# Prompt attention regrouped into multi-block units, with the second transpose set placed inside a GEMM and the last attention overlapped with the gate GEMMs

A Trainium2 kernel in Tile, reviewed for correctness before it was run.

## The reference

~~~python
import math
import functools
import jax
import jax.numpy as jnp
from jax import lax
import numpy as np
D_MODEL = 1024
BATCH = 1
SEQ = 1024
DEPTH = 1
DEC_BATCH = 8
DEC_SEQ = 1
PAST_LEN = 256
PAGE_SIZE = 128
HEAD_DIM = 64
HPG = 4
GROUPS = ((128, 1), (512, 4), (2048, 16))
N_HEADS = len(GROUPS) * HPG
ATTN_W = N_HEADS * HEAD_DIM
ATTN_OUT_W = HPG * HEAD_DIM
D_CONV = D_MODEL
CONV_K = 31
D_FF = int(math.ceil(8 * D_MODEL / 3 / 256)) * 256
D_PLE = 256
N_BUCKETS = 32
MAX_DIST = 2048
BLK = 128
EPS = 1e-6
NEG = -1e30
SCALE = HEAD_DIM ** -0.5
IN_SPLITS = (ATTN_W, 2 * ATTN_W, 3 * ATTN_W, 3 * ATTN_W + 2 * D_CONV)
IN_W = 3 * ATTN_W + 2 * D_CONV + 2 * D_MODEL
kernel_name = 'hybrid_dilated_attn_conformer_conv_decoder_step'
def t5_bucket(dist):
    dist = np.asarray(dist).astype(np.int32)
    max_exact = N_BUCKETS // 2
    d = np.maximum(dist, 1).astype(np.float32)
    large = max_exact + np.floor(np.log(d / max_exact) / np.log(MAX_DIST / max_exact)
                                 * (N_BUCKETS - max_exact)).astype(np.int32)
    large = np.minimum(large, N_BUCKETS - 1)
    return np.where(dist < max_exact, dist, large).astype(np.int32)
def rms_norm(x, g):
    xf = x.astype(jnp.float32)
    y = xf * lax.rsqrt(jnp.mean(xf * xf, axis=-1, keepdims=True) + EPS)
    return (y * g.astype(jnp.float32)).astype(x.dtype)
def layer_norm(x, g, b):
    xf = x.astype(jnp.float32)
    mu = jnp.mean(xf, axis=-1, keepdims=True)
    xc = xf - mu
    y = xc * lax.rsqrt(jnp.mean(xc * xc, axis=-1, keepdims=True) + EPS)
    return (y * g.astype(jnp.float32) + b.astype(jnp.float32)).astype(x.dtype)
def band_dilated_attention(q, k, v, table_g, dil, n_back):
    B, S, H, Dh = q.shape
    L = S // dil
    nb = -(-L // BLK)
    Lp = nb * BLK
    def to_blocks(a):
        a = a.reshape(B, L, dil, H, Dh)
        a = jnp.pad(a, ((0, 0), (0, Lp - L), (0, 0), (0, 0), (0, 0)))
        return a.reshape(B, nb, BLK, dil, H, Dh)
    def with_prev(a):
        prev = jnp.pad(a[:, :-1], ((0, 0), (1, 0), (0, 0), (0, 0), (0, 0), (0, 0)))
        return jnp.concatenate([prev, a], axis=2)
    qb = to_blocks(q)
    kw = with_prev(to_blocks(k))
    vw = with_prev(to_blocks(v))
    qq = np.arange(BLK)[:, None]
    kk = np.arange(2 * BLK)[None, :]
    j = qq + BLK - kk
    band = (j >= 0) & (j <= n_back)
    valid = band[None] & ((np.arange(nb)[:, None, None] > 0) | (kk[None] >= BLK))
    bias = jnp.transpose(table_g[t5_bucket(np.clip(j, 0, n_back) * dil)], (2, 0, 1)).astype(jnp.float32)
    s = jnp.einsum('bnqrhd,bnkrhd->bnrhqk', qb, kw, preferred_element_type=jnp.float32) * SCALE + bias
    s = jnp.where(valid[None, :, None, None], s, NEG)
    lse = jax.nn.logsumexp(s, axis=-1)
    pr = jnp.exp(s - lse[..., None])
    o = jnp.einsum('bnrhqk,bnkrhd->bnqrhd', pr, vw.astype(jnp.float32))
    o = o.reshape(B, Lp, dil, H, Dh)[:, :L].reshape(B, S, H, Dh)
    lse = jnp.transpose(lse, (0, 1, 4, 2, 3)).reshape(B, Lp, dil, H)[:, :L].reshape(B, S, H)
    return o, lse
def gathered_dilated_attention(q, k_all, v_all, table_g, dil, n_back):
    T = q.shape[1]
    hist = k_all.shape[1] - T
    j = np.arange(n_back + 1)
    idx = hist + np.arange(T)[:, None] - j[None, :] * dil
    valid = idx >= 0
    idx = np.maximum(idx, 0)
    kg = k_all[:, idx]
    vg = v_all[:, idx]
    bias = jnp.transpose(table_g[t5_bucket(j * dil)]).astype(jnp.float32)
    s = jnp.einsum('bthd,btjhd->bthj', q, kg, preferred_element_type=jnp.float32) * SCALE + bias[None, None]
    s = jnp.where(valid[None, :, None, :], s, NEG)
    lse = jax.nn.logsumexp(s, axis=-1)
    pr = jnp.exp(s - lse[..., None])
    o = jnp.einsum('bthj,btjhd->bthd', pr, vg.astype(jnp.float32))
    return o, lse
def combine_groups(outs, lses):
    w = jax.nn.softmax(jnp.stack(lses, axis=0), axis=0)
    return jnp.einsum('gbth,gbthd->bthd', w, jnp.stack(outs, axis=0))
def prompt_attention(q, k, v, rel_bias):
    S = q.shape[1]
    outs, lses, bufs = [], [], []
    for g, (win, dil) in enumerate(GROUPS):
        hs = slice(g * HPG, (g + 1) * HPG)
        o, lse = band_dilated_attention(q[:, :, hs], k[:, :, hs], v[:, :, hs], rel_bias[:, hs], dil, win // dil)
        outs.append(o)
        lses.append(lse)
        keep = min(win, S)
        bufs.append(jnp.stack([k[:, S - keep:, hs], v[:, S - keep:, hs]], axis=2))
    return combine_groups(outs, lses), bufs
def sample_attention(q, k, v, rel_bias, kv_caches):
    outs, lses, bufs = [], [], []
    for g, (win, dil) in enumerate(GROUPS):
        hs = slice(g * HPG, (g + 1) * HPG)
        hist = kv_caches[g]
        Lg = hist.shape[1]
        k_all = jnp.concatenate([hist[:, :, 0], k[:, :, hs].astype(hist.dtype)], axis=1)
        v_all = jnp.concatenate([hist[:, :, 1], v[:, :, hs].astype(hist.dtype)], axis=1)
        o, lse = gathered_dilated_attention(q[:, :, hs], k_all, v_all, rel_bias[:, hs], dil, win // dil)
        outs.append(o)
        lses.append(lse)
        n = k_all.shape[1]
        bufs.append(jnp.stack([k_all[:, n - Lg:], v_all[:, n - Lg:]], axis=2))
    return combine_groups(outs, lses), bufs
def conformer_conv(u, hist, conv_w, conv_b, ln_g, ln_b, w_conv_out):
    a, gte = jnp.split(u, 2, axis=-1)
    z = a * jax.nn.sigmoid(gte)
    zc = jnp.concatenate([hist.astype(z.dtype), z], axis=1)
    y = lax.conv_general_dilated(zc, conv_w[:, None, :].astype(z.dtype), window_strides=(1,),
                                 padding='VALID', dimension_numbers=('NWC', 'WIO', 'NWC'),
                                 feature_group_count=D_CONV) + conv_b
    y = layer_norm(y, ln_g, ln_b)
    y = y * jax.nn.sigmoid(y)
    return y @ w_conv_out, zc[:, zc.shape[1] - (CONV_K - 1):]
def decoder_layer(x, p, attn_fn, conv_hist, norm_mix_pre, w_in, conv_w, conv_b, conv_ln_g, conv_ln_b,
                  w_conv_out, w_attn_out, w_out, norm_mix_post, norm_ffn_pre, w_ffn_in, w_ffn_out,
                  norm_ffn_post, ple_norm, w_ple_gate, w_ple_proj):
    B, T, _ = x.shape
    h = rms_norm(x, norm_mix_pre)
    q, k, v, u, gates = jnp.split(h @ w_in, IN_SPLITS, axis=-1)
    q = q.reshape(B, T, N_HEADS, HEAD_DIM)
    k = k.reshape(B, T, N_HEADS, HEAD_DIM)
    v = v.reshape(B, T, N_HEADS, HEAD_DIM)
    o, kv_bufs = attn_fn(q, k, v)
    a = o.reshape(B, T, ATTN_OUT_W).astype(x.dtype) @ w_attn_out
    c, conv_tail = conformer_conv(u, conv_hist, conv_w, conv_b, conv_ln_g, conv_ln_b, w_conv_out)
    g = jax.nn.sigmoid(gates).reshape(B, T, 2, D_MODEL)
    mix = (g[:, :, 0] * a + g[:, :, 1] * c) @ w_out
    x = x + rms_norm(mix, norm_mix_post)
    h2 = rms_norm(x, norm_ffn_pre)
    gg, uu = jnp.split(h2 @ w_ffn_in, 2, axis=-1)
    f = (jax.nn.silu(gg) * uu) @ w_ffn_out
    x = x + rms_norm(f, norm_ffn_post)
    x = x + jax.nn.sigmoid(rms_norm(x, ple_norm) @ w_ple_gate) * (p @ w_ple_proj)
    return x, kv_bufs, conv_tail
def setup_inputs(seed: int = 0) -> dict:
    key = jax.random.key(seed)
    ks = jax.random.split(key, 32)
    f32 = jnp.float32
    def nrm(k, shape, scale):
        return scale * jax.random.normal(k, shape, f32)
    def gain(k, shape):
        return 1.0 + 0.05 * jax.random.normal(k, shape, f32)
    cl = [min(w, PAST_LEN) for (w, _) in GROUPS]
    return {
        'x_prompt': nrm(ks[0], (BATCH, SEQ, D_MODEL), 1.0),
        'x_sample': nrm(ks[1], (DEC_BATCH, DEC_SEQ, D_MODEL), 1.0),
        'p_prompt': nrm(ks[2], (DEPTH, BATCH, SEQ, D_PLE), 1.0),
        'p_sample': nrm(ks[3], (DEPTH, DEC_BATCH, DEC_SEQ, D_PLE), 1.0),
        'cache_kv_w128': nrm(ks[4], (DEPTH, DEC_BATCH, cl[0], 2, HPG, HEAD_DIM), 1.0),
        'cache_kv_w512': nrm(ks[5], (DEPTH, DEC_BATCH, cl[1], 2, HPG, HEAD_DIM), 1.0),
        'cache_kv_w2048': nrm(ks[6], (DEPTH, DEC_BATCH, cl[2], 2, HPG, HEAD_DIM), 1.0),
        'state_conv': nrm(ks[7], (DEPTH, DEC_BATCH, CONV_K - 1, D_CONV), 0.5),
        'rel_bias': nrm(ks[8], (N_BUCKETS, N_HEADS), 0.5),
        'norm_mix_pre': gain(ks[9], (DEPTH, D_MODEL)),
        'w_in': nrm(ks[10], (DEPTH, D_MODEL, IN_W), D_MODEL ** -0.5),
        'conv_w': nrm(ks[11], (DEPTH, CONV_K, D_CONV), CONV_K ** -0.5),
        'conv_b': nrm(ks[12], (DEPTH, D_CONV), 0.02),
        'conv_ln_g': gain(ks[13], (DEPTH, D_CONV)),
        'conv_ln_b': nrm(ks[14], (DEPTH, D_CONV), 0.02),
        'w_conv_out': nrm(ks[15], (DEPTH, D_CONV, D_MODEL), D_CONV ** -0.5),
        'w_attn_out': nrm(ks[16], (DEPTH, ATTN_OUT_W, D_MODEL), ATTN_OUT_W ** -0.5),
        'w_out': nrm(ks[17], (DEPTH, D_MODEL, D_MODEL), D_MODEL ** -0.5),
        'norm_mix_post': gain(ks[18], (DEPTH, D_MODEL)),
        'norm_ffn_pre': gain(ks[19], (DEPTH, D_MODEL)),
        'w_ffn_in': nrm(ks[20], (DEPTH, D_MODEL, 2 * D_FF), D_MODEL ** -0.5),
        'w_ffn_out': nrm(ks[21], (DEPTH, D_FF, D_MODEL), D_FF ** -0.5),
        'norm_ffn_post': gain(ks[22], (DEPTH, D_MODEL)),
        'ple_norm': gain(ks[23], (DEPTH, D_MODEL)),
        'w_ple_gate': nrm(ks[24], (DEPTH, D_MODEL, D_MODEL), D_MODEL ** -0.5),
        'w_ple_proj': nrm(ks[25], (DEPTH, D_PLE, D_MODEL), D_PLE ** -0.5),
    }
def reference(x_prompt, x_sample, p_prompt, p_sample, cache_kv_w128, cache_kv_w512, cache_kv_w2048,
              state_conv, rel_bias, norm_mix_pre, w_in, conv_w, conv_b, conv_ln_g, conv_ln_b, w_conv_out,
              w_attn_out, w_out, norm_mix_post, norm_ffn_pre, w_ffn_in, w_ffn_out, norm_ffn_post,
              ple_norm, w_ple_gate, w_ple_proj):
    caches = (cache_kv_w128, cache_kv_w512, cache_kv_w2048)
    yp, ys = x_prompt, x_sample
    kvp = [[] for _ in GROUPS]
    kvs = [[] for _ in GROUPS]
    convp, convs = [], []
    for i in range(DEPTH):
        lw = (norm_mix_pre[i], w_in[i], conv_w[i], conv_b[i], conv_ln_g[i], conv_ln_b[i], w_conv_out[i],
              w_attn_out[i], w_out[i], norm_mix_post[i], norm_ffn_pre[i], w_ffn_in[i], w_ffn_out[i],
              norm_ffn_post[i], ple_norm[i], w_ple_gate[i], w_ple_proj[i])
        prompt_fn = functools.partial(prompt_attention, rel_bias=rel_bias)
        sample_fn = functools.partial(sample_attention, rel_bias=rel_bias, kv_caches=[c[i] for c in caches])
        zero_hist = jnp.zeros((yp.shape[0], CONV_K - 1, D_CONV), yp.dtype)
        yp, bp, cp = decoder_layer(yp, p_prompt[i], prompt_fn, zero_hist, *lw)
        ys, bs, cs = decoder_layer(ys, p_sample[i], sample_fn, state_conv[i], *lw)
        for g in range(len(GROUPS)):
            kvp[g].append(bp[g])
            kvs[g].append(bs[g])
        convp.append(cp)
        convs.append(cs)
    kv128_p = jnp.stack(kvp[0], axis=0)
    kv512_p = jnp.stack(kvp[1], axis=0)
    kv2048_p = jnp.stack(kvp[2], axis=0)
    conv_p = jnp.stack(convp, axis=0)
    kv128_s = jnp.stack(kvs[0], axis=0)
    kv512_s = jnp.stack(kvs[1], axis=0)
    kv2048_s = jnp.stack(kvs[2], axis=0)
    conv_s = jnp.stack(convs, axis=0)
    return (yp, ys, kv128_p, kv512_p, kv2048_p, conv_p, kv128_s, kv512_s, kv2048_s, conv_s)
_drawn_inputs = setup_inputs
def setup_inputs(seed=0):
    import zlib
    import numpy as np
    out = dict(_drawn_inputs(seed))
    spreads = {}
    factors = {'conv_ln_b': 3.47, 'ple_norm': 23.245}
    for name, (base, spread) in spreads.items():
        noise = np.random.default_rng([zlib.crc32(name.encode()), seed]).standard_normal(out[name].shape)
        drawn = base * np.exp(spread * noise) if base else spread * noise
        out[name] = jnp.asarray(drawn.astype(out[name].dtype))
    for name, factor in factors.items():
        out[name] = (out[name] * factor).astype(out[name].dtype)
    return out
~~~

## The kernel before

This version passed the check below.

Parts that the change does not touch are left out, as marked.

~~~python
from collections import deque
from contextlib import ExitStack
import numpy as np
import concourse.bass as bass
import concourse.tile as tile
from concourse import mybir
from concourse._compat import with_exitstack
from concourse.masks import make_identity
F32 = mybir.dt.float32
F32R = mybir.dt.float32r
AF = mybir.ActivationFunctionType
ALU = mybir.AluOpType
AX = mybir.AxisListType
P = 128
S = 1024
NS = 8
T = S + NS
D = 1024
KT = D // P
DFF = 2816
EPS = 1e-6
NEG = -1e30
GROUPS = ((128, 1), (512, 4), (2048, 16))
CH = ((0, 384), (384, 384), (768, 264))
CW = 384
SLOT = 1032
NSLOT = 43
NRAW = 3
BUD = 2.95
RATE = 0.74
DONE = 0
CYCLES = [x for i in range(6) for x in (("t", i), ("u", i + 2))]
QC = ((0, 258), (258, 258), (516, 258), (774, 258))
LC = ((0, 344), (344, 344), (688, 344))
QN = 258
NH = DFF // P
CLASSIC = 3
NPG = 4
MID = 5
MT0 = ["m", "O"]
GT0 = ["g", "S0", "g", "S1", "g", "PT"]
LQ = 4
LAG = 2
TL = 2
TP = 2
HID = (4, 4, 3, 5, 6)
@with_exitstack
def decoder_step(ctx: ExitStack, tc: tile.TileContext, ins, outs):
    nc = tc.nc
    PSUM = bass.MemoryType.PSUM
    def pool(name, bufs, space=None):
        if space is None:
            return ctx.enter_context(tc.tile_pool(name=name, bufs=bufs))
        return ctx.enter_context(tc.tile_pool(name=name, bufs=bufs, space=space))
# ... lines 55 to 63 left out
    uid = [0]
    def nm(s):
        uid[0] += 1
        return f"{s}_{uid[0]}"
    def act(s, dt=F32):
        return actp.tile([P, SLOT], dt, tag="act", name=nm(s))
    def sc(s, shape=(P, 512)):
        return scp.tile(list(shape), F32, tag="sc", name=nm(s))
    def rl(s):
        return rlp.tile([P, CW], F32, tag="rl", name=nm(s))
    gtags = deque(["g"])
    def bank():
        gtags.rotate(-1)
        t = gtags[-1]
        return (psg if t == "g" else psa).tile([P, 512], F32, tag=t, name=nm("g"))
    ALLM = ["m", "S0", "S1", "PT", "O"]
    mtags = deque(ALLM)
    def misc():
        nonlocal mtags
        mtags.rotate(-1)
        return psa.tile([P, 512], F32, tag=mtags[-1], name=nm("m"))
    pinned = [False]
    class Engine:
        def __init__(self, eng):
            self.eng = eng
        def __getattr__(self, name):
# ... lines 90 to 94 left out
    V, A, G, SY = (Engine(e) for e in (nc.vector, nc.scalar, nc.gpsimd, nc.sync))
    TE = nc.tensor
# ... lines 97 to 105 left out
    def scratch(name, shape):
        return dram.tile(list(shape), F32, name=name)
# ... lines 108 to 113 left out
    d_bias = scratch("d_bias", (P, 4, SLOT))
    d_sbias = [scratch(f"d_sbias{g}", (NS, n, 4)) for g, n in enumerate((128, 64, 16))]
    d_qkv = scratch("d_qkv", (3, NS, 16, 768))
    ident = const.tile([P, P], F32, name="ident")
    make_identity(nc, ident)
    onesD = const.tile([P, 1], F32, name="onesD")
    V.memset(onesD, 1.0 / D)
    mhalf = const.tile([P, 4], F32, name="mhalf")
    V.memset(mhalf, -0.5)
    mhalf2 = const.tile([P, 4], F32, name="mhalf2")
    ysp = const.tile([P, KT, NS], F32, name="ysp")
    taps = const.tile([P, KT, 31], F32, name="taps")
    vecs = const.tile([P, 8, KT], F32, name="vecs")
    NMs = [const.tile([P, 32], F32, name=f"nm{g}") for g in range(3)]
    Ls = [const.tile([P, 32], F32, name=f"l{g}") for g in range(3)]
    osm = const.tile([P, 2, NS], F32, name="osm")
    cc = const.tile([P, 44], F32, name="cc")
# ... lines 131 to 133 left out
    w_emitted = [0, 0]
    def w_cols(w, c0, nk=KT):
        wq.append((w[c0 // P], nk))
        return len(wq) - 1
    def w_rows(w, k):
        wq.append((w[k * P:(k + 1) * P, :].rearrange("p (f m) -> p f m", m=P), 8))
        return len(wq) - 1
    raws = {}
    def load_weight():
        j = w_emitted[0]
        src, n = wq[j]
        r = rawp.tile([P, 8 * P], F32, tag="raw", name=nm("raw"))
        SY.dma_start(r[:, :n * P].rearrange("p (k m) -> p k m", m=P), src)
        raws[j] = r
        w_emitted[0] += 1
    def fetch(j):
        assert w_emitted[1] == j
        while w_emitted[0] < min(j + NRAW, len(wq)):
            load_weight()
        w_emitted[1] += 1
        return raws.pop(j)
    def ensure(i):
        i = min(i, len(wq) - 1)
        while w_emitted[1] <= i:
            while w_emitted[0] < min(w_emitted[1] + NRAW, len(wq)):
                load_weight()
            j = w_emitted[1]
            r, n = raws.pop(j), wq[j][1]
            hi, lo = act("wh", F32R), act("wl", F32R)
            A.activation(hi[:, :n * P], r[:, :n * P], AF.Copy)
            V.tensor_sub(lo[:, :n * P], r[:, :n * P], hi[:, :n * P].bitcast(F32))
            wt[j] = tuple(x[:, :n * P].rearrange("p (k m) -> p k m", m=P) for x in (hi, lo))
            w_emitted[1] += 1
    def W(i):
        return wt[i]
    bg = deque()
    credit = [0]
    def pump(us):
        credit[0] += us
        while credit[0] > 0 and bg:
            try:
                credit[0] -= next(bg[0]) or 1.0
            except StopIteration:
                bg.popleft()
        if not bg:
            credit[0] = 0
    chains, later = deque(), deque()
    def tick(us):
        if chains:
            ch = chains[0]
            ch[1] += us * RATE
            while ch[1] > 0:
                try:
                    ch[1] -= next(ch[0])
                except StopIteration:
                    chains.popleft()
                    break
    def finish(key):
        while any(ch[2] == key for ch in chains):
            tick(5)
    def drain_bg():
        pump(10 ** 9)
    def rng(c):
        return c if isinstance(c, tuple) else CH[c]
    def mm3(ps, n, hi_w, lo_w, xh, xl, first, last):
        TE.matmul(ps, hi_w, xh, start=first, stop=False)
        TE.matmul(ps, hi_w, xl, start=False, stop=False)
        TE.matmul(ps, lo_w, xh, start=False, stop=last)
    def gemm_bank(wi, xs, c, nk=KT, mid=None):
        t0, n = rng(c)
        ps = bank()
        sp = W(wi)
        for k in range(nk):
            if k == MID and mid is not None:
                mid()
            xh, xl = xs[k]
            mm3(ps[:, :n], n, sp[0][:, k], sp[1][:, k],
                xh[:, t0:t0 + n], xl[:, t0:t0 + n], k == 0, k == nk - 1)
        while later:
            later.popleft()()
        return ps
    def gemm_bank_rows(wis, f, xs, c):
        t0, n = rng(c)
        ps = bank()
        nk = len(wis)
        for k in range(nk):
            xh, xl = xs[k]
            sp = W(wis[k])
            mm3(ps[:, :n], n, sp[0][:, f], sp[1][:, f],
                xh[:, t0:t0 + n], xl[:, t0:t0 + n], k == 0, k == nk - 1)
        return ps
    def split_to(src, hi, lo, c):
        t0, n = rng(c)
        A.activation(hi[:, t0:t0 + n], src, AF.Copy)
        V.tensor_sub(lo[:, t0:t0 + n], src, hi[:, t0:t0 + n].bitcast(F32))
    def tok_blocks(c):
        n = rng(c)[1]
        return [(b, b * P, min(P, n - b * P)) for b in range((n + P - 1) // P)]
    def token_rstd(acc, c):
        ps = misc()
        for b, o, n in tok_blocks(c):
            TE.transpose(ps[:n, o:o + P], acc[:, o:o + n], ident)
        cs = colp.tile([P, 3], F32, tag="col", name=nm("cs"))
        pv = ps[:, :CW].rearrange("p (b f) -> p b f", f=P)
        nb, rest = divmod(rng(c)[1], P)
        if rest:
            V.memset(cs, 1.0)
            V.tensor_reduce(cs[:rest, nb:nb + 1], pv[:rest, nb:nb + 1], axis=AX.X, op=ALU.add)
        V.tensor_reduce(cs[:, :nb], pv[:, :nb], axis=AX.X, op=ALU.add)
        r0 = colp.tile([P, 3], F32, tag="col", name=nm("r0"))
        V.tensor_scalar(r0, cs, 1.0 / D, EPS, op0=ALU.mult, op1=ALU.add)
        r1 = colp.tile([P, 3], F32, tag="col", name=nm("r1"))
        G.tensor_tensor(r1, r0, mhalf[:, :3], op=ALU.pow)
        return r1
    def bcast_cols(r1, c):
        rb = misc()
        for b, o, n in tok_blocks(c):
            TE.transpose(rb[:, o:o + n], r1[:n, b:b + 1].to_broadcast([n, P]), ident[:n, :n])
        return rb
    class SumSq:
        def __init__(self, c, parts=1):
            self.n, self.acc = rng(c)[1], [None] * parts
        def add(self, f, src):
            n, e = self.n, f % len(self.acc)
            if self.acc[e] is None:
                self.acc[e] = rl("acc")
                A.activation(self.acc[e][:, :n], src, AF.Square)
                return
            sq = rl("sq")
            A.activation(sq[:, :n], src, AF.Square)
            V.tensor_add(self.acc[e][:, :n], self.acc[e][:, :n], sq[:, :n])
        def total(self):
# ... lines 266 to 268 left out
            return self.acc[0]
    def split_alt(src, hi, lo, c, f):
        t0, n = rng(c)
        A.activation(hi[:, t0:t0 + n], src, AF.Copy)
        V.tensor_sub(lo[:, t0:t0 + n], src, hi[:, t0:t0 + n].bitcast(F32))
    def split_scaled(src, g, hi, lo, c):
        t0, n = rng(c)
        A.activation(hi[:, t0:t0 + n], src, AF.Identity, scale=g)
        V.scalar_tensor_tensor(lo[:, t0:t0 + n], src, g, hi[:, t0:t0 + n].bitcast(F32),
                               op0=ALU.mult, op1=ALU.subtract)
    def chunk_slots(name):
        sl = [act(name) for _ in range(4)]
        return sl, [sl[f // 2][:, f % 2 * CW:(f % 2 + 1) * CW] for f in range(KT)]
    def load_chunk(sl, src, c, i0=0):
        t0, n = rng(c)
        for i, s in enumerate(sl[i0:], i0):
            SY.dma_start(s[:, :2 * CW].rearrange("p (f t) -> p f t", t=CW)[:, :, :n],
                         src[2 * i:2 * i + 2, :, t0:t0 + n].rearrange("f p t -> p f t"))
    U0 = 2304
    wi_gate, wi_a, wi_qkv = {}, {}, {}
    triples = [(g, hp) for g in range(3) for hp in range(2)]
    for i in range(2):
        wi_gate[i] = w_cols(w_in, U0 + D + i * P)
        wi_a[i] = w_cols(w_in, U0 + i * P)
    for kind, i in CYCLES:
# ... lines 294 to 296 left out
        else:
            g, hp = triples[i]
            for j in range(3):
                wi_qkv[i, j] = w_cols(w_in, j * 768 + g * 256 + hp * P)
    wi_gB = [w_cols(w_in, U0 + 3 * D + i * P) for i in range(KT)]
    wi_gA = [w_cols(w_in, U0 + 2 * D + i * P) for i in range(KT)]
# ... lines 303 to 351 left out
    def setup():
# ... lines 353 to 357 left out
        for cp in range(4):
# ... lines 359 to 370 left out
            V.tensor_reduce(ysp[:, cp * 2:cp * 2 + 2, :],
                            pr[:, :480].rearrange("p (c b t) -> p c b t", c=2, t=30),
                            axis=AX.X, op=ALU.add)
            for e in range(2):
                ct = cp * 2 + e
                V.tensor_scalar(ysp[:, ct], ysp[:, ct], vec(V_CONVB, ct), None, op0=ALU.add)
            yield
        tab = colp.tile([32, 12], F32, tag="tab", name="tab", bufs=1)
        SY.dma_start(tab, ins["rel_bias"])
        oh = sc("oh", (32, 390))
        SY.dma_start(oh, ins["oh"])
        ps, pc = misc(), misc()
        for g in range(3):
            tg = tab[:, g * 4:(g + 1) * 4]
            TE.matmul(ps[:4, g * 130:(g + 1) * 130], tg, oh[:, g * 130:(g + 1) * 130], start=True, stop=True)
            TE.matmul(pc[:, g * 4:(g + 1) * 4], oh[:, g * 130:g * 130 + P], tg, start=True, stop=True)
        r = act("brow")
        G.memset(r[:4], NEG)
        for g, o in enumerate((127, 511, 768)):
            V.tensor_copy(r[:4, o:o + 129], ps[:4, g * 130:g * 130 + 129])
        SY.dma_start(d_row, r[:4])
        for h in range(4):
            SY.dma_start(d_bias[:, h, :], d_row[h:h + 1].to_broadcast([P, SLOT]))
        c = colp.tile([P, 12], F32, tag="bcol", name="bcol", bufs=1)
        V.tensor_copy(c, pc[:, :12])
        for g, d in enumerate(d_sbias):
            n = d.shape[1]
            SY.dma_start(d.rearrange("b i h -> i b h"),
# ... lines 399 to 404 left out
        for g in range(2):
            b = act("bias")
            SY.dma_start(b[:, :1024].rearrange("p (h k) -> p h k", h=4), skewed(g * 384 + 127, P, 256))
            biases.append(b)
            yield
        b = act("bias")
        G.memset(b[:, :512], NEG)
        bv = b[:, :512].rearrange("p (h k) -> p h k", h=4)
        for i in range(2):
            SY.dma_start(bv[i * 64:(i + 1) * 64, :, i * 64:(i + 1) * 64], skewed(896, 64, 64))
        biases.append(b)
        yield
        for d, per, o in zip(d_sbias, (8, 4, 1), (0, 32, 48)):
            SY.dma_start(sbias[:, o:o + 4 * per], d.rearrange("b (k s) h -> (b k) (s h)", s=per))
        G.memset(sbias[:, 52:64], NEG)
        SY.dma_start(sbias[0:P:16, 52:64], ins["rel_bias"][0:1].to_broadcast([NS, 12]))
        yield
        mtags = deque(["m"])
    biases = []
    sbias = const.tile([P, 64], F32, name="sbias")
    ys = [None] * KT
    ysum = [None]
    def conv(ct, z, t38):
        ya = act("y")
        A.activation(ya[:, :S], z[:, :S], AF.Identity, scale=taps[:, ct, 30:31], bias=vec(V_CONVB, ct))
        yield 0.2
        for d in range(1, 31):
            V.scalar_tensor_tensor(ya[:, d:S], z[:, :S - d], taps[:, ct, 30 - d:31 - d], ya[:, d:S],
                                   op0=ALU.mult, op1=ALU.add)
            yield 1.2
        V.scalar_tensor_tensor(ya[:, S:T], t38[:, 30:38], taps[:, ct, 30:31], ysp[:, ct],
                               op0=ALU.mult, op1=ALU.add)
        ys[ct] = ya
        if ct == 1:
            ysum[0] = act("ysum")
            V.tensor_add(ysum[0][:, :T], ys[0][:, :T], ya[:, :T])
        elif ct > 1:
            V.tensor_add(ysum[0][:, :T], ysum[0][:, :T], ya[:, :T])
        yield 1.3
    def pos_views(dst, src, g, t0, n):
        npr = min(n, S - t0)
        if g == 0:
            yield dst[:, t0:t0 + npr], src[:, :npr]
        elif g == 1:
            l0, nl = t0 // 4, npr // 4
            yield (dst[:, :S].rearrange("p (r l) -> p l r", r=4)[:, l0:l0 + nl, :],
                   src[:, :npr].rearrange("p (l r) -> p l r", r=4))
        else:
            l0, nl = t0 // 16, npr // 16
            dv = dst[:, :S].rearrange("p (j r i l) -> p l j i r", j=2, r=4, i=2)
            sv = src[:, :npr].rearrange("p (l j i r) -> p l j i r", j=2, i=2, r=4)
            for i in range(2):
                yield dv[:, l0:l0 + nl, :, i, :], sv[:, :, :, i, :]
    def stat_col(g, blk, head):
        if g == 0:
            return blk * 4 + head
        if g == 1:
            return (blk % 2) * 16 + head * 4 + blk // 2
        return (blk // 4) * 16 + head * 4 + blk % 4
    def o_view(o, g, blk):
        if g == 0:
            return o[:, blk * P:(blk + 1) * P]
        if g == 1:
            r, half = blk // 2, blk % 2
            return o[:, :S].rearrange("p (l r) -> p r l", r=4)[:, r, half * P:(half + 1) * P]
        j, r = blk // 4, blk % 4
        return o[:, :S].rearrange("p (l j i r) -> p j r i l", j=2, i=2, r=4)[:, j, r]
    def attn_steps(g, hp, qT, kT, vtok, oT, release):
        for blk in range(8):
            prev = (blk > 0) if g == 0 else (blk % 2 == 1) if g == 1 else False
            ko = 0 if prev else 128
            st = {}
            def qk(blk=blk, prev=prev, ko=ko, st=st):
                k0 = (blk - 1) * P if prev else blk * P
                nk = 256 - ko
                sp = [psa.tile([P, 512], F32, tag=f"S{h}", name=nm("S")) for h in range(2)]
                for h in range(2):
                    TE.matmul(sp[h][:, ko:256], qT[h * 64:(h + 1) * 64, blk * P:(blk + 1) * P],
                              kT[h * 64:(h + 1) * 64, k0:k0 + nk], start=True, stop=True)
                e = sc("E")
                for h in range(2):
                    head = hp * 2 + h
                    col = stat_col(g, blk, head)
                    if g < 2:
                        bv = biases[g][:, head * 256 + ko:(head + 1) * 256]
                    else:
                        bv = biases[g][:, head * P:(head + 1) * P]
                    ev = e[:, h * 256 + ko:(h + 1) * 256]
                    V.tensor_tensor_reduce(ev, sp[h][:, ko:256], bv, op0=ALU.add, op1=ALU.min,
                                           scale=-1.0, scalar=3e38, accum_out=NMs[g][:, col:col + 1])
                    A.activation(ev, ev, AF.Exp, scale=-1.0, bias=NMs[g][:, col:col + 1],
                                 accum_out=Ls[g][:, col:col + 1])
                st["e"] = e
            def pt(prev=prev, st=st):
                ps = psa.tile([P, 512], F32, tag="PT", name=nm("PT"))
                e = st["e"]
                for h in range(2):
                    for kb in range(0 if prev else 1, 2):
                        o = (h * 2 + kb) * P
                        TE.transpose(ps[:, o:o + P], e[:, o:o + P], ident)
                p = sc("PTs")
                if prev:
                    A.activation(p, ps, AF.Copy)
                else:
                    A.activation(p.rearrange("p (h b q) -> p h b q", h=2, b=2)[:, :, 1],
                                 ps.rearrange("p (h b q) -> p h b q", h=2, b=2)[:, :, 1], AF.Copy)
                st["p"] = p
            def pv(blk=blk, prev=prev, st=st):
                ps = psa.tile([P, 512], F32, tag="O", name=nm("O"))
                p = st["p"]
                kbs = range(0 if prev else 1, 2)
                for kb in kbs:
                    for h in range(2):
                        TE.matmul(ps[h * 64:(h + 1) * 64, :P], vtok[:, (blk - 1 + kb) * P + h * 64:(blk - 1 + kb) * P + (h + 1) * 64],
                                  p[:, (h * 2 + kb) * P:(h * 2 + kb + 1) * P],
                                  start=kb == kbs[0], stop=kb == kbs[-1])
                dst = o_view(oT, g, blk)
                src = ps[:, :P] if g < 2 else ps[:, :P].rearrange("p (i l) -> p i l", i=2)
                A.activation(dst, src, AF.Copy)
                if blk == 7:
                    SY.dma_start(d_o[g, hp], oT[:, :S])
            steps.append((qk, pt, pv))
    steps = deque()
    flight = deque()
    def attn_slot():
        new = steps.popleft() if steps else None
        if len(flight) > 1 and flight[1] is not None:
            flight[1][2]()
        if len(flight) > 1:
            flight.pop()
        if new is not None:
            new[0]()
        if flight and flight[0] is not None:
            flight[0][1]()
        flight.appendleft(new)
    def attn_busy():
        return bool(steps) or any(f is not None for f in flight)
    def qkv_out(i):
        g, hp = triples[i]
        ps = misc()
        TE.transpose(ps[:24, :P], held["s"], ident)
        r = sc("nrow", (24, P))
        A.activation(r, ps[:24, :P], AF.Copy)
        SY.dma_start(d_qkv[:, :, :, g * 256 + hp * P:g * 256 + (hp + 1) * P].rearrange("j b k f -> (j b) k f"),
                     r.rearrange("p (o f) -> p o f", o=1).to_broadcast([24, 16, P]))
        Lg = caches[g].shape[1]
        for j in range(2):
            SY.dma_start(kvs[g][:, Lg - 1, j, 2 * hp:2 * hp + 2, :].rearrange("b h d -> b (h d)"),
                         r[(j + 1) * NS:(j + 2) * NS])
    def kv_prompt_out(g, hp, dst, srcT):
        d = dst[g][hp]
        if g == 0:
            SY.dma_start(d, srcT[:, S - P:S])
        elif g == 1:
            SY.dma_start(d.rearrange("p (r l) -> p r l", r=4),
                         srcT[:, :S].rearrange("p (r l) -> p r l", r=4)[:, :, P:])
        else:
            SY.dma_start(d, srcT[:, :S])
    def to_tok(srcT, name):
        tok = act(name)
        for b0 in range(0, 8, 4):
            ps = misc()
            for e in range(4):
                TE.transpose(ps[:, e * P:(e + 1) * P], srcT[:, (b0 + e) * P:(b0 + e + 1) * P], ident)
            A.activation(tok[:, b0 * P:(b0 + 4) * P], ps, AF.Copy)
        return tok
    held = {}
    def triple_bank(i, j, c):
        g, hp = triples[i]
        t0, n = CH[c]
        if c == 0:
            held[j] = act("qkv"[j] + "T")
            if j == 0:
                held["s"] = colp.tile([P, 24], F32, tag="samp", name=nm("samp"), bufs=2)
        ps = gemm_bank(wi_qkv[i, j], hs, c)
        for dst, src in pos_views(held[j], ps, g, t0, n):
            A.activation(dst, src, AF.Copy, scale=0.125 if j == 0 else 1.0)
        if c == 2:
            A.activation(held["s"][:, j * NS:(j + 1) * NS], ps[:, S - t0:T - t0], AF.Copy,
                         scale=0.125 if j == 0 else 1.0)
    def triple_done(i):
        g, hp = triples[i]
        qT, kT, vT = held[0], held[1], held[2]
        qkv_out(i)
        vtok = to_tok(vT, "vtok")
        kv_prompt_out(g, hp, vTo, vT)
        kv_prompt_out(g, hp, kTo, kT)
        oT = act("oT")
        attn_steps(g, hp, qT, kT, vtok, oT, None)
        if i == 5:
            bg.append(sample_attention())
    ohl = []
    def sample_attention():
        def spread(j):
            return d_qkv[j].rearrange("b k f -> (b k) f")
        qkv = act("sq")
        SY.dma_start(qkv[:, :768], spread(0))
        score = colp.tile([P, 16, 4], F32, tag="score", name="score", bufs=1)
        V0 = [c.rearrange("b s t h d -> b s t (h d)") for c in caches]
        c0 = V0[0].rearrange("b (kc s) t f -> (b kc) s t f", s=8)
        c1 = V0[1].rearrange("b (kc s x) t f -> (b kc) s x t f", s=4, x=4)
        c2 = V0[2].rearrange("b (kc x) t f -> (b kc) x t f", x=16)
        def load_kv(qi, t):
            kt = act("skv")
            kv = kt[:, :1024].rearrange("p (s f) -> p s f", s=4)
            if qi < 2:
                SY.dma_start(kv, c0[:, qi * 4:(qi + 1) * 4, t, :])
            elif qi == 2:
                SY.dma_start(kv, c1[:, :, 0, t, :])
            else:
                SY.dma_start(kv[:, 0], c2[:, 0, t, :])
# ... lines 616 to 619 left out
        for qi in range(4):
# ... lines 621 to 628 left out
            V.tensor_reduce(score[:, qi * 4:(qi + 1) * 4, :],
                            kt[:, :1024].rearrange("p (s h d) -> p s h d", s=4, d=64),
                            axis=AX.X, op=ALU.add)
            yield
        sv = score.rearrange("p s h -> p (s h)")
        V.tensor_add(sv, sv, sbias)
        mx = colp.tile([P, 4], F32, tag="smx", name="smx", bufs=1)
        V.tensor_reduce(mx, score.rearrange("p s h -> p h s"), axis=AX.X, op=ALU.max)
        ps = misc()
        TE.transpose(ps[:4, :P], mx, ident)
        m4 = colp.tile([4, NS], F32, tag="m4", name="m4", bufs=1)
        V.tensor_reduce(m4, ps[:4, :P].rearrange("h (b k) -> h b k", k=16), axis=AX.X, op=ALU.max)
        m4x = colp.tile([4, NS, 16], F32, tag="m4x", name="m4x", bufs=1)
        V.tensor_copy(m4x, m4.rearrange("h (b o) -> h b o", o=1).to_broadcast([4, NS, 16]))
        ps = misc()
        TE.transpose(ps[:, :4], m4x.rearrange("h b k -> h (b k)"), ident[:4, :4])
        yield
        mb = colp.tile([P, 1, 4], F32, tag="mb", name="mb", bufs=1)
        V.tensor_copy(mb[:, 0], ps[:, :4])
        V.tensor_sub(score, score, mb.to_broadcast([P, 16, 4]))
        A.activation(sv, sv, AF.Exp)
        l4 = colp.tile([P, 4], F32, tag="l4", name="l4", bufs=1)
        V.tensor_reduce(l4, score.rearrange("p s h -> p h s"), axis=AX.X, op=ALU.add)
        yield
        acc = act("sacc")
        for qi in range(4):
# ... lines 655 to 658 left out
            yield
            dst = acc[:, :256] if qi == 0 else acc[:, 256:512]
            V.tensor_reduce(dst, kt[:, :1024].rearrange("p (s f) -> p f s", s=4), axis=AX.X, op=ALU.add)
            if qi:
                V.tensor_add(acc[:, :256], acc[:, :256], acc[:, 256:512])
# ... lines 664 to 667 left out
        selbt = cc[:, 36:44]
        for hp in range(2):
            TE.matmul(ps[:, hp * 8:hp * 8 + 8], acc[:, hp * P:(hp + 1) * P], selbt, start=True, stop=True)
            TE.matmul(ps[:, 16 + hp * 8:24 + hp * 8], acc[:, 512 + hp * P:512 + (hp + 1) * P], selbt,
                      start=True, stop=True)
        rd = colp.tile([P, 16], F32, tag="srd", name="srd", bufs=1)
        V.reciprocal(rd, ps[:, 16:32])
        V.tensor_mul(osm.rearrange("p a b -> p (a b)"), ps[:, :16], rd)
        yield
    def combine():
        self32 = act("sel32")
        SY.dma_start(self32[:16, :1024], ins["sel16"])
        sel = act("sel", F32R)
        A.activation(sel[:16, :1024], self32[:16, :1024], AF.Copy)
        stt = []
        for which, src in ((0, NMs), (1, Ls)):
            per = []
            for g in range(3):
                ps = misc()
# ... lines 687 to 706 left out
            if which == 0:
                M = act("cM")
# ... lines 709 to 768 left out
    def a_evac(i, c, sig, zs, ps):
        t0, n = CH[c]
        if c == 0:
            z = act("z")
            zs[i] = z, colp.tile([P, 38], F32, tag="t38", name=nm("t38"), bufs=4)
# ... lines 774 to 793 left out
    def u_pair(i):
        sig, zs = {}, {}
        for c in range(3):
            ensure(wi_gate[i] + 1)
            u_banks(i, c, sig)
            if c == DONE and done:
                triple_done(done.pop())
            pump(BUD)
        for c in range(3):
            ensure(wi_a[i] + 1)
            a_banks(i, c, sig, zs)
            attn_slot()
            pump(BUD)
    def first_pairs():
        nonlocal gtags, mtags
        mtags, gtags = deque(MT0), deque(GT0)
        sig, zs = {}, {}
        pinned[0] = True
        A.activation(mhalf2, mhalf, AF.Sigmoid)
        xin[0] = chunk_slots("xin")
# ... lines 814 to 836 left out
        for f in range(3, 6):
            norm_plain(1, f)
        g1 = gemm_bank(wi_gate[1], hs, 0, mid=lambda: norm_factor(r1, 0))
        u_evac(0, 0, sig, g0, rbx[0])
        a_evac(0, 0, sig, zs, a0)
# ... lines 842 to 848 left out
        a_evac(1, 0, sig, zs, a1)
        g0 = gemm_bank(wi_gate[0], hs, 1, mid=lambda: norm_factor(r1, 1))
        r2 = token_rstd(t, 2)
        u_evac(0, 1, sig, g0, rbx[1])
        rb = []
        a0 = gemm_bank(wi_a[0], hs, 1, mid=lambda: rb.append(bcast_cols(r2, 2)))
        norm_apply(2, range(2), rb[0])
        a_evac(0, 1, sig, zs, a0)
# ... lines 857 to 866 left out
            a_evac(i, 2, sig, zs, gemm_bank(wi_a[i], hs, 2))
            ensure(wi_a[1] + 2 + i)
        norm_apply(1, range(KT), rbx[1])
        xin.clear()
        pinned[0] = False
        mtags, gtags = deque(["m"]), deque(["g"])
    def triple(i):
        for j in range(3):
            for c in (0, 2, 1) if i == 0 and j == 0 else range(3):
                ensure(wi_qkv[i, j] + 1)
                triple_bank(i, j, c)
                attn_slot()
                pump(BUD)
        while attn_busy():
            attn_slot()
        done.append(i)
    done = []
    first_pairs()
    bg.appendleft(setup())
    for kind, i in CYCLES:
        (u_pair if kind == "u" else triple)(i)
    while attn_busy():
        attn_slot()
    def layer_norm():
        for c in range(3):
            t0, n = CH[c]
            mb = misc()
            TE.matmul(mb[:, :n], onesD.to_broadcast([P, P]), ysum[0][:, t0:t0 + n], start=True, stop=True)
            sq = SumSq(c)
            for f in range(KT):
                yv = ys[f][:, t0:t0 + n]
                V.tensor_sub(yv, yv, mb[:, :n])
                sq.add(f, yv)
                if f % 2:
                    yield
            r1 = token_rstd(sq.total(), c)
            yield
            rb = bcast_cols(r1, c)
            for f in range(KT):
                yv = ys[f][:, t0:t0 + n]
                V.scalar_tensor_tensor(yv, yv, vec(V_LNG, f), rb[:, :n], op0=ALU.mult, op1=ALU.mult)
                s = rl("sw")
                A.activation(s[:, :n], yv, AF.Sigmoid, bias=vec(V_LNB, f))
                V.scalar_tensor_tensor(yv, yv, vec(V_LNB, f), s[:, :n], op0=ALU.add, op1=ALU.mult)
                yield
    mtags, gtags = deque(["m", "O"]), deque(["g", "S0", "g", "S1", "g", "PT"])
    bg.append(combine())
    bg.append(layer_norm())
    for wis, dst in ((wi_gB, d_gB), (wi_gA, d_gA)):
        for i in range(KT):
            for c in range(3):
                ensure(wis[i] + 1)
                t0, n = CH[c]
                ps = gemm_bank(wis[i], hs, c)
                s = rl("sg")
                A.activation(s[:, :n], ps[:, :n], AF.Sigmoid)
                SY.dma_start(dst[i, :, t0:t0 + n], s[:, :n])
                pump(BUD)
    drain_bg()
    ss = [(act("sh", F32R), act("sl", F32R)) for _ in range(KT)]
    def swish():
        for c in range(3):
            t0, n = CH[c]
            for f in range(KT):
                split_alt(ys[f][:, t0:t0 + n], ss[f][0], ss[f][1], c, f)
                yield
    bg.append(swish())
    ensure(wi_A[1])
    mA = [act("mA") for _ in range(KT)]
    for c in range(3):
        t0, n = CH[c]
        for f in range(KT):
            ga = rl("ga")
            SY.dma_start(ga[:, :n], d_gA[f, :, t0:t0 + n])
            ps = gemm_bank_rows(wi_A, f, ohl, c)
            V.tensor_mul(mA[f][:, t0:t0 + n], ps[:, :n], ga[:, :n])
            if c == 1 and f == 0:
                ensure(wi_C[0])
            pump(1)
    drain_bg()
    def blocks(wis, fn, per, nc_=3):
        for b0 in range(0, len(wis), per):
            blk = wis[b0:b0 + per]
            for c in range(nc_):
                for e, wi in enumerate(blk):
                    if c == 0:
                        ensure(wi + (1 if e + 1 < len(blk) else 0))
                    fn(b0 + e, wi, c)
                    if c == nc_ - 1:
                        ensure(blk[-1] + 1 + min(e, 3))
    mtags, gtags = deque(["m"]), deque(["g", "S0", "g", "S1", "g", "PT", "O"])
    mixs = [None] * KT
    def c_bank(f, wi, c):
# ... lines 960 to 968 left out
    blocks(wi_C, c_bank, 3)
    def residual_norm(c, mv, rb, v_post, d_res, sq2, per):
        t0, n = c
        for f in range(KT):
            m = mv(f)
            if f % per == 0:
                k = min(per, KT - f)
                res = act("res")
                SY.dma_start(res[:, :k * n].rearrange("p (f t) -> p f t", t=n),
                             d_res[f:f + k, :, t0:t0 + n].rearrange("f p t -> p f t"))
            V.scalar_tensor_tensor(m, m, vec(v_post, f), rb[:, :n], op0=ALU.mult, op1=ALU.mult)
            V.tensor_add(m, m, res[:, f % per * n:(f % per + 1) * n])
            sq2.add(f, m)
            yield f, m
    ms = [[act("mo") for _ in range(4)] for _ in range(2)]
    def m_q(f, q):
        return ms[q // 2][f // 2][:, f % 2 * 2 * QN + q % 2 * QN:][:, :QN]
    def mix_chain(q, sq):
# ... lines 987 to 991 left out
        sq2 = SumSq(c)
        for f, m in residual_norm(c, lambda f: m_q(f, q), rb, V_MIXPOST, xT_in, sq2, 4):
            SY.dma_start(d_x1[f, :, t0:t0 + n], m)
            yield 1.0
# ... lines 996 to 1004 left out
    def token_sums(p):
        for j in range(4):
            tsum[p][j] = act("th", F32R), act("tl", F32R)
        for k in range(4):
            b11, b12, b21, b22 = (m_q(f, 2 * p + h) for f in (k, k + 4) for h in range(2))
            t = [rl("t") for _ in range(4)]
            for x, a, b in ((0, b12, b11), (2, b22, b12), (1, b22, 0), (3, b21, 1)):
                V.tensor_sub(t[x][:, :QN], a, t[b][:, :QN] if isinstance(b, int) else b)
                hi, lo = (y[:, k * QN:(k + 1) * QN] for y in tsum[p][x])
                A.activation(hi, t[x][:, :QN], AF.Copy)
                V.tensor_sub(lo, t[x][:, :QN], hi.bitcast(F32))
                yield 0.7
# ... lines 1017 to 1057 left out
    def prepare(j):
        a, b = fetch(wi_st[j]), fetch(wi_st[j] + 1)
        H = 4 * P
        a1, a2, b1, b2 = a[:, :H], a[:, H:], b[:, :H], b[:, H:]
        w = prods[j] = {}
        def split(src, hi, lo):
            A.activation(hi, src, AF.Copy)
            V.tensor_sub(lo, src, hi.bitcast(F32))
        def halves(hi, lo):
            return [(hi[:, i * H:(i + 1) * H], lo[:, i * H:(i + 1) * H]) for i in range(2)]
        hi, lo = act("wah", F32R), act("wal", F32R)
# ... lines 1069 to 1294 left out
_INS = ['x_prompt', 'x_sample', 'p_prompt', 'p_sample', 'cache_kv_w128', 'cache_kv_w512', 'cache_kv_w2048',
# ... lines 1296 to 1298 left out
_TILED = ('w_in', 'w_conv_out', 'w_out', 'w_ffn_in', 'w_ple_gate')
_VECS = ('norm_mix_pre', 'conv_b', 'conv_ln_g', 'conv_ln_b', 'norm_mix_post', 'norm_ffn_pre',
         'norm_ffn_post', 'ple_norm')
_OUTS = {'yT': (KT, P, T), 'kT0': (2, P, 128), 'kT1': (2, P, 512), 'kT2': (2, P, 1024),
# ... lines 1303 to 1329 left out
def kernel(**inputs):
# ... lines 1331 to 1336 left out
    for name, a in laid.items():
        arrays[f"in_{name}_dram"] = a
        ins[name] = nc.dram_tensor(f"in_{name}_dram", a.shape, mybir.dt.from_np(a.dtype), kind="ExternalInput").ap()
    for name, shape in _OUTS.items():
        outs[name] = nc.dram_tensor(f"out_{name}_dram", shape, F32, kind="ExternalOutput").ap()
# ... lines 1342 to 1352 left out
~~~

## The change

The change processes prompt attention in units of two 128-token blocks (groups 0 and 1) or four (group 2). The score and output PSUM banks are thereby filled more fully, in group 2 the transpose bank too, and each unit needs one output evacuation. A unit passes through two slots: scores first, then the first half's transposes. The second half's transposes are queued in `mids` and issued in the middle of the next projection GEMM, and the output matmuls open the following slot. The attention of the last triple is no longer drained on its own; it runs beside the gate GEMMs, and `attn_done` then releases the PSUM tags and queues `combine` and `layer_norm`.

~~~diff
--- before.py
+++ after.py
@@ -203,10 +203,13 @@
         t0, n = rng(c)
         ps = bank()
         sp = W(wi)
         for k in range(nk):
-            if k == MID and mid is not None:
-                mid()
+            if k == MID:
+                if mid is not None:
+                    mid()
+                if mids:
+                    mids.popleft()()
             xh, xl = xs[k]
             mm3(ps[:, :n], n, sp[0][:, k], sp[1][:, k],
                 xh[:, t0:t0 + n], xl[:, t0:t0 + n], k == 0, k == nk - 1)
         while later:
@@ -460,86 +463,107 @@
             return blk * 4 + head
         if g == 1:
             return (blk % 2) * 16 + head * 4 + blk // 2
         return (blk // 4) * 16 + head * 4 + blk % 4
-    def o_view(o, g, blk):
-        if g == 0:
-            return o[:, blk * P:(blk + 1) * P]
-        if g == 1:
-            r, half = blk // 2, blk % 2
-            return o[:, :S].rearrange("p (l r) -> p r l", r=4)[:, r, half * P:(half + 1) * P]
-        j, r = blk // 4, blk % 4
-        return o[:, :S].rearrange("p (l j i r) -> p j r i l", j=2, i=2, r=4)[:, j, r]
-    def attn_steps(g, hp, qT, kT, vtok, oT, release):
-        for blk in range(8):
-            prev = (blk > 0) if g == 0 else (blk % 2 == 1) if g == 1 else False
-            ko = 0 if prev else 128
-            st = {}
-            def qk(blk=blk, prev=prev, ko=ko, st=st):
-                k0 = (blk - 1) * P if prev else blk * P
-                nk = 256 - ko
-                sp = [psa.tile([P, 512], F32, tag=f"S{h}", name=nm("S")) for h in range(2)]
+    class Unit:
+        def __init__(self, g, hp, n, qT, kT, vtok, oT):
+            self.g, self.hp, self.n, self.ops = g, hp, n, (qT, kT, vtok, oT)
+            per = 2 if g < 2 else 4
+            self.blks = range(n * per, (n + 1) * per)
+            self.last = self.blks[-1] == 7
+            self.halves = (self.blks[:per // 2], self.blks[per // 2:])
+            self.e, self.p = [None, None], [None, None]
+        def prev(self, blk):
+            return (blk > 0) if self.g == 0 else (blk % 2 == 1) if self.g == 1 else False
+        def at(self, blk, h, kb):
+            half, i = divmod(blk - self.blks[0], len(self.halves[0]))
+            return half, ((h * 2 + kb) if self.g < 2 else (i * 2 + h)) * P
+        def qk(self):
+            g, hp = self.g, self.hp
+            qT, kT = self.ops[:2]
+            sp = [psa.tile([P, 512], F32, tag=f"S{h}", name=nm("S")) for h in range(2)]
+            cols, o = {}, 0
+            for blk in self.blks:
+                nk = 256 if self.prev(blk) else P
+                cols[blk] = o, nk
                 for h in range(2):
-                    TE.matmul(sp[h][:, ko:256], qT[h * 64:(h + 1) * 64, blk * P:(blk + 1) * P],
-                              kT[h * 64:(h + 1) * 64, k0:k0 + nk], start=True, stop=True)
-                e = sc("E")
+                    TE.matmul(sp[h][:, o:o + nk], qT[h * 64:(h + 1) * 64, blk * P:(blk + 1) * P],
+                              kT[h * 64:(h + 1) * 64, (blk + 1) * P - nk:(blk + 1) * P], start=True, stop=True)
+                o += nk
+            for i, half in enumerate(self.halves):
+                self.e[i] = e = sc("E")
+                for blk in half:
+                    o, nk = cols[blk]
+                    for h in range(2):
+                        head = hp * 2 + h
+                        col = stat_col(g, blk, head)
+                        if g < 2:
+                            bv = biases[g][:, (head + 1) * 256 - nk:(head + 1) * 256]
+                        else:
+                            bv = biases[g][:, head * P:(head + 1) * P]
+                        c1 = self.at(blk, h, 1)[1] + P
+                        ev = e[:, c1 - nk:c1]
+                        V.tensor_tensor_reduce(ev, sp[h][:, o:o + nk], bv, op0=ALU.add, op1=ALU.min,
+                                               scale=-1.0, scalar=3e38, accum_out=NMs[g][:, col:col + 1])
+                        A.activation(ev, ev, AF.Exp, scale=-1.0, bias=NMs[g][:, col:col + 1],
+                                     accum_out=Ls[g][:, col:col + 1])
+        def pt(self, i):
+            ps = psa.tile([P, 512], F32, tag="PT", name=nm("PT"))
+            e, half = self.e[i], self.halves[i]
+            for blk in half:
                 for h in range(2):
-                    head = hp * 2 + h
-                    col = stat_col(g, blk, head)
-                    if g < 2:
-                        bv = biases[g][:, head * 256 + ko:(head + 1) * 256]
-                    else:
-                        bv = biases[g][:, head * P:(head + 1) * P]
-                    ev = e[:, h * 256 + ko:(h + 1) * 256]
-                    V.tensor_tensor_reduce(ev, sp[h][:, ko:256], bv, op0=ALU.add, op1=ALU.min,
-                                           scale=-1.0, scalar=3e38, accum_out=NMs[g][:, col:col + 1])
-                    A.activation(ev, ev, AF.Exp, scale=-1.0, bias=NMs[g][:, col:col + 1],
-                                 accum_out=Ls[g][:, col:col + 1])
-                st["e"] = e
-            def pt(prev=prev, st=st):
-                ps = psa.tile([P, 512], F32, tag="PT", name=nm("PT"))
-                e = st["e"]
-                for h in range(2):
-                    for kb in range(0 if prev else 1, 2):
-                        o = (h * 2 + kb) * P
+                    for kb in range(0 if self.prev(blk) else 1, 2):
+                        o = self.at(blk, h, kb)[1]
                         TE.transpose(ps[:, o:o + P], e[:, o:o + P], ident)
-                p = sc("PTs")
-                if prev:
-                    A.activation(p, ps, AF.Copy)
-                else:
-                    A.activation(p.rearrange("p (h b q) -> p h b q", h=2, b=2)[:, :, 1],
-                                 ps.rearrange("p (h b q) -> p h b q", h=2, b=2)[:, :, 1], AF.Copy)
-                st["p"] = p
-            def pv(blk=blk, prev=prev, st=st):
-                ps = psa.tile([P, 512], F32, tag="O", name=nm("O"))
-                p = st["p"]
-                kbs = range(0 if prev else 1, 2)
+            self.p[i] = p = sc("PTs")
+            if self.g == 2 or self.prev(half[0]):
+                A.activation(p, ps, AF.Copy)
+            else:
+                A.activation(p.rearrange("p (h b q) -> p h b q", h=2, b=2)[:, :, 1],
+                             ps.rearrange("p (h b q) -> p h b q", h=2, b=2)[:, :, 1], AF.Copy)
+        def pv(self):
+            g = self.g
+            vtok, oT = self.ops[2:]
+            ps = psa.tile([P, 512], F32, tag="O", name=nm("O"))
+            for i, blk in enumerate(self.blks):
+                kbs = range(0 if self.prev(blk) else 1, 2)
                 for kb in kbs:
                     for h in range(2):
-                        TE.matmul(ps[h * 64:(h + 1) * 64, :P], vtok[:, (blk - 1 + kb) * P + h * 64:(blk - 1 + kb) * P + (h + 1) * 64],
-                                  p[:, (h * 2 + kb) * P:(h * 2 + kb + 1) * P],
-                                  start=kb == kbs[0], stop=kb == kbs[-1])
-                dst = o_view(oT, g, blk)
-                src = ps[:, :P] if g < 2 else ps[:, :P].rearrange("p (i l) -> p i l", i=2)
-                A.activation(dst, src, AF.Copy)
-                if blk == 7:
-                    SY.dma_start(d_o[g, hp], oT[:, :S])
-            steps.append((qk, pt, pv))
+                        half, o = self.at(blk, h, kb)
+                        k0 = (blk - 1 + kb) * P + h * 64
+                        TE.matmul(ps[h * 64:(h + 1) * 64, i * P:(i + 1) * P], vtok[:, k0:k0 + 64],
+                                  self.p[half][:, o:o + P], start=kb == kbs[0], stop=kb == kbs[-1])
+            b0 = self.blks[0]
+            if g == 0:
+                dst, src = oT[:, b0 * P:(b0 + 2) * P], ps[:, :256]
+            elif g == 1:
+                dst, src = oT[:, :S].rearrange("p (l r) -> p r l", r=4)[:, b0 // 2], ps[:, :256]
+            else:
+                dst = oT[:, :S].rearrange("p (l j i r) -> p j r i l", j=2, i=2, r=4)[:, b0 // 4]
+                src = ps.rearrange("p (r i l) -> p r i l", r=4, i=2)
+            A.activation(dst, src, AF.Copy)
+            if self.last:
+                SY.dma_start(d_o[g, self.hp], oT[:, :S])
     steps = deque()
-    flight = deque()
+    flight = [None]
+    mids = deque()
     def attn_slot():
-        new = steps.popleft() if steps else None
-        if len(flight) > 1 and flight[1] is not None:
-            flight[1][2]()
-        if len(flight) > 1:
-            flight.pop()
-        if new is not None:
-            new[0]()
-        if flight and flight[0] is not None:
-            flight[0][1]()
-        flight.appendleft(new)
+        while mids:
+            mids.popleft()()
+        u = flight[0]
+        if u is not None and u.p[0] is None:
+            u.pt(0)
+            mids.append(lambda: u.pt(1))
+            return
+        if u is not None:
+            u.pv()
+        flight[0] = steps.popleft() if steps else None
+        if flight[0] is not None:
+            flight[0].qk()
     def attn_busy():
-        return bool(steps) or any(f is not None for f in flight)
+        return bool(steps) or flight[0] is not None
+    def attn_steps(g, hp, qT, kT, vtok, oT):
+        steps.extend(Unit(g, hp, n, qT, kT, vtok, oT) for n in range(4 if g < 2 else 2))
     def qkv_out(i):
         g, hp = triples[i]
         ps = misc()
         TE.transpose(ps[:24, :P], held["s"], ident)
@@ -589,9 +613,9 @@
         vtok = to_tok(vT, "vtok")
         kv_prompt_out(g, hp, vTo, vT)
         kv_prompt_out(g, hp, kTo, kT)
         oT = act("oT")
-        attn_steps(g, hp, qT, kT, vtok, oT, None)
+        attn_steps(g, hp, qT, kT, vtok, oT)
         if i == 5:
             bg.append(sample_attention())
     ohl = []
     def sample_attention():
@@ -884,10 +908,8 @@
     first_pairs()
     bg.appendleft(setup())
     for kind, i in CYCLES:
         (u_pair if kind == "u" else triple)(i)
-    while attn_busy():
-        attn_slot()
     def layer_norm():
         for c in range(3):
             t0, n = CH[c]
             mb = misc()
@@ -908,11 +930,14 @@
                 s = rl("sw")
                 A.activation(s[:, :n], yv, AF.Sigmoid, bias=vec(V_LNB, f))
                 V.scalar_tensor_tensor(yv, yv, vec(V_LNB, f), s[:, :n], op0=ALU.add, op1=ALU.mult)
                 yield
-    mtags, gtags = deque(["m", "O"]), deque(["g", "S0", "g", "S1", "g", "PT"])
-    bg.append(combine())
-    bg.append(layer_norm())
+    def attn_done():
+        nonlocal mtags, gtags
+        mtags, gtags = deque(["m", "O"]), deque(["g", "S0", "g", "S1", "g", "PT"])
+        bg.append(combine())
+        bg.append(layer_norm())
+    rest = [attn_done]
     for wis, dst in ((wi_gB, d_gB), (wi_gA, d_gA)):
         for i in range(KT):
             for c in range(3):
                 ensure(wis[i] + 1)
@@ -920,8 +945,12 @@
                 ps = gemm_bank(wis[i], hs, c)
                 s = rl("sg")
                 A.activation(s[:, :n], ps[:, :n], AF.Sigmoid)
                 SY.dma_start(dst[i, :, t0:t0 + n], s[:, :n])
+                if attn_busy():
+                    attn_slot()
+                elif rest:
+                    rest.pop()()
                 pump(BUD)
     drain_bg()
     ss = [(act("sh", F32R), act("sl", F32R)) for _ in range(KT)]
     def swish():
~~~

## The check

The check is the build for the chip, then a run in the instruction-level simulator with its race detector on. The run must end, and the outputs must be finite and agree with the reference within bounds. The ways it can end:

A. it passes
B. a data race: two accesses to the same memory (SBUF, PSUM or DRAM) that nothing orders, a PSUM bank conflict among them
C. a semaphore race: a wait that different increments can meet, or an increment or clear that is not ordered with a wait and can change what the wait sees
D. deadlock or hang: instructions wait on each other for ever, whether the build finds the cycle, the simulator stops, or the run times out
E. NaN or inf turns up in an output or on the way
F. wrong values: finite, but they differ from the reference by more than the check allows
G. a read of memory that was never written or still holds another tile's data, or an access out of bounds
H. the build refuses the kernel: no space, an operand or instruction that the hardware rules do not allow, or a check of the builder such as low-precision accumulation
I. the chip stops the program with an error

## The review, before the run

**Score banks.** `cols` packs the blocks into S0 and S1. Group 0 unit 0 uses 128+256=384 columns, its other units 512, group 1 384, and group 2 4×128=512. All fit one 2 KiB bank. Each score matmul is a complete group (`start=True, stop=True`) on its own columns. Head 0 (rows 0–63) always writes S0 and head 1 always S1, so two row tiles never share a bank. VectorE alone reads these banks, and Tile orders it after the matmuls by bank.

**Column maps.**
- For g<2, `at` gives `(h*2+kb)*P`, so `ev = e[:, c1-nk:c1]` is `h*256:(h+1)*256`, or its upper half when there is no previous block. This matches the old layout.
- The bias slice `(head+1)*256-nk` also matches the old one.
- For g=2 the four 128-column pieces `(i*2+h)*P` cover E, PT and PTs completely, so the full copy `A.activation(p, ps, AF.Copy)` reads only written data.
- Blocks without a previous block still copy and read only kb=1.

**Output bank.** This was the main numeric suspicion, because several accumulation groups now share O. The Trainium skill's PSUM page says a first matmul clears the written bits of the whole bank in the quadrants it touches. Here block i finishes both kb steps before block i+1 starts. The two heads use partitions 0–63 and 64–127, which are different quadrants. No open group is cleared, and finished data stays readable, as `to_tok` already relies on.

**Evacuation views.**
- Group 0 writes 256 contiguous columns.
- Group 1 takes r = b0//2 with all 256 l, equal to the two old halves.
- Group 2 takes j = b0//4 with shape [P,4,2,64] on both sides. PSUM block r sits at r*128, and i,l are ordered as before. Three free dimensions already occur in `pos_views`.

**Unit sequencing.** A slot with `p[0] is None` issues `pt(0)` and queues `pt(1)`. The queue empties at `k == MID` (5 < 8) or at the next `attn_slot`, always before `pv`. The lambda captures the local `u`. The transposes inside an open GEMM group write PT, a different bank. The drain loop in `triple` finishes each unit before the next `triple_done`.

**Slots of `sc`.** E0 and E1 are live together. p0 can take E0's slot after its transposes, and p1 can take E1's. For a unit's own tiles two buffers would suffice, and the next unit's E follows `pv`. PT's second tile waits only for the copy into p0. There is no cycle.

**Tail.** Triple 5 has two units and needs five slots. Three fall in `u_pair(7)` and two after the first gate banks. `attn_done` runs after the third gate bank. Until then `gtags` is g only and `mtags` is m only, so S0, S1, PT and O are not shared with a live unit. `combine` and `layer_norm` still enter `bg` behind `sample_attention` and conv 7, and only once the last unit is finished, so `ysum`, `osm`, `NMs`, `Ls` and `d_o` are complete in code order. `rest` is certain to be popped within the 48 gate banks.

**Slots of `act`.** This deserves the least trust, since vtok and oT now outlive the start of the gates. The estimate is hs 16, ys 8, ysum 1, z 2, bias 1, attention 4 and two split weights 4, which is 36 of 43. A few sample-attention tiles would make about 40. By the pump budget conv 6 is still running then, so sample attention has probably not started.

**Names.** `mids` is bound before `first_pairs()` runs. `o_view` is removed, and no shown code still calls it. Parts of `combine` are hidden.

Numerics per block are unchanged: the same fp32 matmuls, exponentials and statistic columns.

Chances: A 87%, B 2%, C 1%, D 4%, E 1%, F 2%, G 1%, H 2%, I 0%.

Forecast: A

## The result

The version passed the check. It also gave the right result on a Trainium2 chip.

## Which parts matter

Each of these was run through the same check:

- the change without its part at lines 207 to 208 (from `if k == MID and mid is not None:`) of the kernel before: passed the check

## Why

The partial run settles one point. With the test in `gemm_bank` put back to `if k == MID and mid is not None:`, nothing is taken from `mids` inside a GEMM, and the check still passes. The second transpose set is then issued by `while mids: mids.popleft()()` at the head of the next `attn_slot`, before `u.pv()`. The mid-GEMM place therefore affects placement, not results. The rest is read from the code.

**Output bank.** Several accumulation groups now share one O tile. The Trainium skill's PSUM page says that a first matmul clears the written bits of its whole bank in the quadrants it touches, but leaves the data. `for i, blk in enumerate(self.blks)` is the outer loop, so block i has added both its kb parts before block i+1 issues `start=kb == kbs[0]`. The heads write partitions 0–63 and 64–127, which are different quadrants. With kb as the outer loop, in groups 0 and 1 another block's start would fall between a block's two parts. On a chip the second part would then overwrite the first, giving finite wrong values.

**Score banks.** The two heads read different rows of the array, and `tag=f"S{h}"` gives each its own bank. The fullest unit uses 512 columns: 256+256 or 4×128. Packing both heads into one bank would have put two row tiles in it, which the same page reports as a collision when both write one bank and quadrant at the same time.

**E and PTs layout.** For groups 0 and 1, `at` puts head h and part kb at `(h * 2 + kb) * P`, the old layout. A block without a previous one writes, copies and reads only kb = 1. For group 2, `(i * 2 + h) * P` fills all four pieces, so the full copy taken under `self.g == 2` meets no unwritten column. Taking the half copy there would have left two of the four pieces of `p` unwritten for `pv` to read.

**PT inside an open GEMM.** `psa` has five tags of one bank each. Two slots per tag would need ten banks of the eight, and no `psa` tile passes a `bufs=` of its own, so PT has one slot. In code order, `pt(0)` and its copy to `p` precede the GEMM, so PT can be freed before `pt(1)` needs it. The GEMM's own bank comes from `gtags`, which holds only `"g"` while units are live. `attn_done` widens `gtags` only once `attn_busy()` is false.

Had the tags been widened before the gate loop, the rotation g, S0, g, S1, g, PT would first have given PT to the sixth gate bank. The last `pt(1)` falls in the second, which would have taken S0, so this order would not have put a GEMM in PT around it. A rotation that did would make the transposes wait for a bank whose release needs the GEMM's later matmuls. Tile may move those ahead, so the code does not settle whether that merely stalls or fails at the build. None of this was run.

**Tail.** Triple 5 has two units: scores, first transposes, outputs plus the next scores, first transposes, outputs. That makes five slots. Three fall in `u_pair(7)` and two after the first two gate banks. The third gate bank runs `rest.pop()()`, far within 48 banks and before `drain_bg()`. `combine` thus follows the last `SY.dma_start(d_o[g, self.hp], oT[:, :S])` in code order, which Tile's tracking needs.

**Not settled.** The slot counts of `scp` and the peak use of the 43 `act` slots come from code partly left out. The pass shows that they suffice, not by how much. No run isolates the bank packing, the output order or the delayed `attn_done`. Speed is not shown.

## On a chip

The simulator pass left open whether the new bank packing stays free of collisions at the chip's own timing; the result shows no wrong value from it in the reported run, since the version also gave the right result on a Trainium2 chip. That rests on the stated result. Timing, and behaviour over repeated runs, are shown by nothing here.

## The review in hindsight

The forecast was right. The deciding step was the O bank: "Here block i finishes both kb steps before block i+1 starts", read off the loop order and joined with the quadrants of the two heads. The five-slot count for triple 5 closed the other large risk, and it matches the code trip by trip.

"The transposes inside an open GEMM group write PT, a different bank" is true, and the review's Tail paragraph gives the reason: until `attn_done`, `gtags` is g only, so PT is not shared with a live unit. The number of `psa` tags against eight banks, with no `bufs=` of its own on any `psa` tile, would have added that PT has only one slot. One place was thinner.

The `act` count, 36 of 43 or about 40 with a few sample-attention tiles, was an estimate, and the lower figure leaned on "has probably not started". The review marked it as the place of least trust, which was fair with parts of the code left out.

## What to carry to other kernels

When several accumulation groups are packed into one PSUM bank, check that each group ends before the next one starts in the same quadrants, because the start clears written bits over the whole bank. When work is queued into the middle of another accumulation, check that the outer bank cannot come from the tag which the inner work needs, and, where tags rotate, which tag the outer accumulation gets while the inner work is queued. Check that a queue with an early place is also emptied at a fixed point before its product is read, as `mids` is in `attn_slot` before `u.pv()`; here the run without the early place passed.
